# A change to a kernel

A Trainium2 kernel in raw Bass. Each change is traced through the code before it is run; then its result is given, and at the end why.

## The inputs

From the reference program:

~~~python
D_MODEL = 1024
BATCH = 1
SEQ = 512
DEPTH = 2
MIX_WIDTH = D_MODEL
GDN_HEADS = 4
GDN_DK = D_MODEL // 8
GDN_DV = D_MODEL // 8
GDN_CONV = 4
GDN_CHUNK = 64
GDN_QK = GDN_HEADS * GDN_DK
GDN_V = GDN_HEADS * GDN_DV
SC_WIDTH = D_MODEL // 4
SC_CONV = 3
DIFF_HEADS = 4
DIFF_DV = D_MODEL // 16
DIFF_DQK = DIFF_DV // 2
DIFF_QK = DIFF_HEADS * 2 * DIFF_DQK
DIFF_V = DIFF_HEADS * DIFF_DV
ATTN_BLOCK = 128
REL_BUCKETS = 32
REL_MAX_DIST = 128
PEER_HEADS = 8
PEER_KEYS = 128
PEER_EXPERTS = PEER_KEYS * PEER_KEYS
PEER_TOPK = 16
PEER_DKEY = D_MODEL // 4
PEER_BLOCK = 128
EPS = 1e-6
IN_SPLITS = (GDN_QK, GDN_QK, GDN_V, GDN_V, GDN_HEADS, GDN_HEADS,
             SC_WIDTH, SC_WIDTH, SC_WIDTH,
             DIFF_QK, DIFF_QK, DIFF_V)
IN_WIDTH = 2 * GDN_QK + 2 * GDN_V + 2 * GDN_HEADS + 3 * SC_WIDTH + 2 * DIFF_QK + DIFF_V
kernel_name = 'hybrid_gdn_shortconv_diffattn_peer'
_drawn_inputs = setup_inputs
def setup_inputs(seed: int = 0) -> dict:
    key = jax.random.key(seed)
    ks = jax.random.split(key, 20)
    f32 = jnp.float32
    def nrm(k, shape, scale):
        return jax.random.normal(k, shape, f32) * scale
    dt = jnp.exp(jax.random.uniform(ks[6], (DEPTH, GDN_HEADS), f32, math.log(1e-3), math.log(1e-1)))
    return {
        'x': nrm(ks[0], (BATCH, SEQ, D_MODEL), 1.0),
        'rel_bias': nrm(ks[1], (REL_BUCKETS, DIFF_HEADS), 0.5),
        'attn_norm': 1.0 + nrm(ks[2], (DEPTH, D_MODEL), 0.02),
        'w_in': nrm(ks[3], (DEPTH, D_MODEL, IN_WIDTH), D_MODEL ** -0.5),
        'gdn_conv': nrm(ks[4], (DEPTH, GDN_CONV, 2 * GDN_QK + GDN_V), GDN_CONV ** -0.5),
        'gdn_a_log': jnp.log(jax.random.uniform(ks[5], (DEPTH, GDN_HEADS), f32, 1.0, 16.0)),
        'gdn_dt_bias': dt + jnp.log(-jnp.expm1(-dt)),
        'gdn_out_norm': 1.0 + nrm(ks[7], (DEPTH, GDN_DV), 0.02),
        'sc_conv': nrm(ks[8], (DEPTH, SC_CONV, SC_WIDTH), SC_CONV ** -0.5),
        'diff_q_norm': 1.0 + nrm(ks[9], (DEPTH, DIFF_DQK), 0.02),
        'diff_k_norm': 1.0 + nrm(ks[10], (DEPTH, DIFF_DQK), 0.02),
        'diff_lambda': nrm(ks[11], (DEPTH, 4, DIFF_DQK), 0.1),
        'diff_subln': 1.0 + nrm(ks[12], (DEPTH, DIFF_DV), 0.02),
        'w_out': nrm(ks[13], (DEPTH, MIX_WIDTH, D_MODEL), MIX_WIDTH ** -0.5),
        'ffn_norm': 1.0 + nrm(ks[14], (DEPTH, D_MODEL), 0.02),
        'peer_wq': nrm(ks[15], (DEPTH, D_MODEL, PEER_HEADS * PEER_DKEY), D_MODEL ** -0.5),
        'peer_keys': nrm(ks[16], (DEPTH, PEER_HEADS, 2, PEER_KEYS, PEER_DKEY // 2), (PEER_DKEY // 2) ** -0.5),
        'peer_u': nrm(ks[17], (DEPTH, PEER_EXPERTS, D_MODEL), D_MODEL ** -0.5),
        'peer_v': nrm(ks[18], (DEPTH, PEER_EXPERTS, D_MODEL), 0.25),
    }
def setup_inputs(seed=0):
    import zlib
    import numpy as np
    out = dict(_drawn_inputs(seed))
    spreads = {}
    factors = {'gdn_out_norm': 3.085, 'diff_q_norm': 3.234, 'diff_k_norm': 3.213, 'diff_subln': 3.407}
    for name, (base, spread) in spreads.items():
        noise = np.random.default_rng([zlib.crc32(name.encode()), seed]).standard_normal(out[name].shape)
        drawn = base * np.exp(spread * noise) if base else spread * noise
        out[name] = jnp.asarray(drawn.astype(out[name].dtype))
    for name, factor in factors.items():
        out[name] = (out[name] * factor).astype(out[name].dtype)
    return out
~~~

## The kernel

This version passes the check below. Parts that the changes do not touch are left out, as marked.

~~~python
import math
from contextlib import ExitStack
import concourse.bass as bass
import numpy as np
from concourse import mybir
P = 128
D = 1024
SEQ = 512
DEPTH = 2
TILES = SEQ // P
PAIRS = DEPTH * TILES
KC = D // P
# ... lines 13 to 62 left out
def order_of_banks(t):
    front, out = front_of(t), []
    out += [f"nT{i}.{k}" for k in front for i in range(2)]
    out += banks_of("pj", 0, front) + banks_of("pj", 1, front)
    out += [f"{n}.{t}" for n in ("gcum", "grow") if t == 0]
    out += [f"xT{i}.{t}" for i in range(3)]
    out += banks_of("pj", 2, front) + banks_of("pj", 3, front)
    out += [f"{n}.{t}" for n in
            ([] if t == 0 else ["sT0", "sT1", "gcum", "grow"])
            + ["cN0", "cN1", "cN2", "qhT", "khT", "kbT", "kk", "qk"] + (["sT0", "sT1"] if t == 0 else []) + ([] if opens(t) else ["qgT"]) + ["X0"]
            + [f"{n}{m}" for m in range(1, LEVELS - 1) for n in ("X", "D", "DT")] + ["dT", "X6", "DT6"]
            + ([] if opens(t) else ["wT"]) + ["vn", "oo", "sn", "lg00", "lg01", "yT", "lg10", "lg11"]
            + [n for h in range(2) for n in (f"aT{h}", f"lg{h+2}0", f"lg{h+2}1", f"pv{h}")] + ["aT2", "pv2", "aT3", "pv3", "zT"]]
    tails = TAILS[t]
    out += banks_of("op", 0, tails) if t else []
    out += [f"mT{i}.{k}" for k in tails for i in range(2)]
    for part in score_parts(t):
        out += [f"wq{i}.{k}" for g in groups_of(part) for k in tails for i in part if i in blocks_of(g)]
        out += [f"{n}{i}.{k}" for k in tails for n in ("qT", "sc") for i in part]
    out += [f"nT{i}.{k}" for k in back_of(t) for i in range(2)]
    out += [n for g in range(4) for n in banks_of("pj", g, back_of(t))]
    return out
def weights_of(t):
    out = []
    if front_of(t):
        out += [("pj", g, front_of(t)) for g in range(4)]
    if TAILS[t]:
        out += [("op", 0, TAILS[t])] + [("wq", g, TAILS[t]) for g in range(2)]
    if back_of(t):
        out += [("pj", g, back_of(t)) for g in range(4)]
    return out
BANKS = 4
WEIGHTS = [(t, kind, g, who) for t in range(PAIRS) for kind, g, who in weights_of(t)]
FIRST_ITEM = {(kind, g, k): PIECES * i for i, (t, kind, g, who) in enumerate(WEIGHTS) for k in who}
PRODUCT = {banks_of(kind, g, who)[-1]: PIECES * i + PIECES for i, (t, kind, g, who) in enumerate(WEIGHTS)}
HELD_AT = {}
for _i, (_t, _kind, _b, _who) in enumerate(WEIGHTS):
    for _p in range(PIECES):
        if (_kind, _b, _p) in HELD:
            HELD_AT[PIECES * _i + _p] = HELD.index((_kind, _b, _p))
EARLY = 5 * PIECES
def buffers():
    loads, arrives, last, count, turn = {}, {}, {}, {}, 0
    for i in range(PIECES * len(WEIGHTS)):
        layer, kept = WEIGHTS[i // PIECES][3][0] // TILES, False
        if i in HELD_AT:
            b = WSLOTS + HELD_AT[i]
            kept = last.get(b, -1) in HELD_AT and WEIGHTS[last[b] // PIECES][3][0] // TILES == layer
        elif i < EARLY:
            b = i % (WSLOTS + len(HELD))
        else:
            b, turn = turn % WSLOTS, turn + 1
        if not kept:
            loads[i], count[b] = (b, last.get(b)), count.get(b, 0) + 1
        arrives[i], last[b] = (b, 16 * count[b]), i
    return loads, arrives
LOADS, ARRIVES = buffers()
ALL_BANKS = [n for t in range(PAIRS) for n in order_of_banks(t)]
BANK = {n: (i % BANKS, i // BANKS + 1) for i, n in enumerate(ALL_BANKS)}
FIRST_OUT = banks_of("op", 0, TAILS[0])
BANK.update({"ba.0": (BANKS + 1, 1), FIRST_OUT[0]: (BANKS, 1), FIRST_OUT[1]: (BANKS + 1, 2)})
FULL = {}
_seen = [0] * (BANKS + len(FIRST_OUT))
for _n in ALL_BANKS + ["ba.0"] + FIRST_OUT:
    _seen[BANK[_n][0]] += _n not in PRODUCT
    FULL[_n] = _seen[BANK[_n][0]]
TIMES = {"mx_ready": LEVELS, "eg_ready": 3, "gate_arg": 2, "g_ready": 2, "lg_ready": 8, "exp_ready": 8, "attn_ready": 4,
         "gates_arg": 2, "gates_exp": 2, "gelu_ready": 2, "gated": 2, "coef_ready": 2, "idx_ready": 2, "idxR_ready": 2}
def nth(name, k, i=1):
# ... lines 132 to 139 stand in the diff
    5: 'n0:V n1:U pj0:UUUUU pj2:UUUUU pj3:UUU xT:UV pj4:UUU pj5:U pj6:VUU pj7:U conv:RU cN:UUUVV kbT:VUUUU X0:UUUUV L1:UUU L2:VUUUU L3:UUVU L4:UUU L5:UU L6:UUUUVUV wT:GUUS vn:CUUUU sn:UV y:UUUUVUUV pv3:UUUUUUU op0:UUUUUUUUUUU op1:UUUVVU wq0:UUUUUUUUUUUUUUUUUU wq1:UUU wq2:UUUUU wq3:UUU sc:U r4:VV r6:V r9:VV r10:VV r12:GV r13:R r14:CV r16:V r17:V r18:VN r19:V r21:V turn:U',
    6: 'n0:V n1:UUUUUUUUUUU pj0:UUUUU pj1:RVU pj2:UUUUUUUU pj3:UUUUUU xT:UUUUUUUUU pj4:UUUU pj5:UUU pj6:UUUUUU pj7:UUUUUUUU cN:VUV kbT:V X0:VUV L1:GUU L2:UVUUU L3:UV L4:V L5:VUU L6:CUVU wT:VUUSU vn:UVUU sn:V y:UV at1:V at2:UV at3:U pv3:UUUUUUU op0:UUUU op1:UUUUUU wq0:UUU wq1:UUUUUUUUU wq2:UUUUU wq3:UUUUUUUUU sc:VU r2:VV r3:VV r5:R r6:V r9:GVV r10:V r12:V r13:N r14:U r15:C r16:VUVV r19:U turn:U',
    7: 'n0:UUU n1:VU pj1:U pj2:UV pj3:UUUUUUUU pj4:VU pj5:UUU pj6:UU pj7:VUUU conv:VUUUUU cN:UUV kbT:UUUVUU X0:R L1:UUUUUUUUV L2:VUUU L3:V L4:UUUV L5:UVVUUUUUU L6:UUU wT:UUUU vn:GUUUU sn:CV y:SUUUV at1:VVV at2:UVV at3:U pv3:UUUV op0:UUUU op1:UUUUUUVUU nm:UU wq0:UUUU wq1:UUUUUUUUU wq2:UUUUUUUUU wq3:UVU sc:UUV r0:V r1:UVUU r2:UVUV r4:VURU r5:G r6:VUUCV r8:VVN r9:VV r10:VUVUUUUU r11:UU r12:UUUUUURU r13:UUUUV r14:UUVUU r15:UUUUVU r16:UUVUUU r17:UUVUUUUUU r18:UU r19:VUUVUUUUUU r20:UUV r21:UUUUUUUUUUUU turn:UUUUUU',
    8: 'end:UUUUUUUGUVUCVUUSUVUUVUUUUUVURUVVUVVVUUVUVUUUUUVVUUUUVUUUUUUUUUUUUUUUVUUUUGUUUUCVVVVVVVVVVVSVVVVVV',
}
def schedule():
    out, row = {}, 0
    per_tile = {"U": K, "V": 2 * NV, "R": 2, "G": 2, "C": 2, "S": 1, "N": 1}
    n = dict.fromkeys(per_tile, 0)
    for t in range(PAIRS + 1):
        out[t] = []
        for part in PLAN[t].split():
            where, kinds = part.split(":")
            for kind in kinds:
                out[t].append((where, kind, n[kind] // per_tile[kind], n[kind] % per_tile[kind], row))
                n[kind] += 1
                row += {"U": 1, "V": UNIT}.get(kind, 0)
    assert all(n[k] == PAIRS * per_tile[k] for k in n), n
    return out
ORDER = schedule()
ROWS = [(kind, k, n) for t in ORDER for _, kind, k, n, _ in ORDER[t] for _ in range({"U": 1, "V": UNIT}.get(kind, 0))]
OUTPUT_AT = {"lg0": (0, 1, 2, 3), "y": (4, 5), "pv0": (6,), "pv1": (7,), "pv3": (8, 9, 10, 11)}
STRIPS_AT = {"kbT": 0, "X0": 1, "D1": 2, "D2": 3}
STRIPS_BACK = {"X0": 0, "L1": 1, "L2": 2, "L3": 3}
KEYS_AT = {"L4": (0,), "D4": (1,), "D5": (2,), "D6": (3,), "wT": (4,), "nm": (5, 6, 7)}
KEYS_BACK = {"L6": (0, 1), "wT": (2,), "vn": (3,), "y": (4,), "mT": (5, 6, 7)}
QUARTER = P // UNIT
WBUFS = 4
AHEAD = 2
def build(nc, x, rel_bias, attn_norm, w_in, gdn_conv, gdn_a_log, gdn_dt_bias, gdn_out_norm, sc_conv, diff_q_norm,
          diff_k_norm, diff_lambda, diff_subln, w_out, ffn_norm, peer_wq, peer_keys, peer_u, peer_v,
          bucket_onehot, out, strip_scr, keys_scr, par_scr, proj_scr):
    f32, i32, u32 = mybir.dt.float32, mybir.dt.int32, mybir.dt.uint32
    ALU = mybir.AluOpType
    ACT = mybir.ActivationFunctionType
    AX = mybir.AxisListType.X
    ctx = ExitStack()
    with ctx:
        def sb(name, cols, dt=f32):
            return ctx.enter_context(nc.sbuf_tensor(name, [P, cols], dt))
        def sem(name):
            return ctx.enter_context(nc.semaphore(name))
        hbuf = sb("hbuf", TILES * D)
        ring = sb("ring", SLOTS * D)
        held = sb("held", len(HELD) * PIECE)
        par1, lam2, taps, sctaps, keys_in = ring[:, 0:P_W], ring[:, 2368:2624], ring[:, 2688:4224], ring[:, 4224:4480], ring[:, 4480:8576]
        bucket_of, bias_of, bias_wide, sketch, keys_out = ring[:, 8576:9600], ring[:, 9600:9604], ring[:, 9664:10176], ring[:, 10240:10896], ring[:, 11008:15104]
        sT_first, xs_first, gates_w, gates_in = ring[:, 1408:2176], ring[:, 2176:2436], ring[:, 15104:15168], ring[:, 15168:15176]
        gbc_first, ya_first, yb_first = ring[:, 2688:3200], ring[:, 3200:3456], ring[:, 3456:3712]
        wring = sb("wring", WSLOTS * PIECE)
        nT = sb("nT", D)
        n2A = sb("n2A", D)
        proj, projB = sb("proj", IN_W), sb("projB", IN_W)
        par = sb("par", P_W)
        state = sb("state", GH * P)
        strip = sb("strip", 4 * STRIP)
        keyT = sb("keyT", 2 * SEQ)
        vcache = sb("vcache", TILES * 256)
        ident = sb("ident", P)
        triu = sb("triu", P)
        ones = sb("ones", P)
        depth = sb("depth", P)
        stack = sb("stack", QUARTER)
        wv = sb("wv", WBUFS * UNIT * QUARTER)
        idxU, idxR = (sb("idxU0", K, i32), sb("idxU1", K, i32)), sb("idxR", K, i32)
        gateU = (sb("gateU0", K), sb("gateU1", K))
        hid, coefR = sb("hid", K), sb("coefR", K)
        small = sb("small", 224)
        ar = sb("arena", 4096)
        work = [ctx.enter_context(nc.psum_tensor(f"work{b}", [P, 512], f32)) for b in range(BANKS)]
        accs = ctx.enter_context(nc.psum_tensor("accs", [P, D], f32))
        n2U = ctx.enter_context(nc.psum_tensor("n2U", [P, D], f32))
        acc = [accs[:, 512 * c:512 * c + 512] for c in range(2)]
        idle = acc + [n2U[:, 512 * c:512 * c + 512] for c in range(2)]
        work += idle[2:]
        S = {n: sem(n) for n in (
            "var_ready", "sd_ready", "h1_copied", "h2_copied", "ssq1_ready", "ssq2_ready", "normed1", "normed2",
            "conv_done", "silu_done", "gate_arg", "gate_exp", "gate_ln", "g_ready", "gc_ready",
            "eg_ready", "et_arg", "et_ready", "qk_scaled", "kb_ready", "qg_ready", "kd_ready", "mx_ready", "TT_ready",
            "at_ready", "z_silu", "y_ready", "ysc_ready", "dqk_ready", "kv_stored",
            "lg_ready", "exp_ready", "attn_ready", "yd_ready", "acc_read", "gb_sig",
            "dve_chain", "par_loaded", "keys_loaded", "gates_arg", "gates_exp", "gelu_ready", "gated", "coef_ready")}
        full = [sem(f"bank_full{b}") for b in range(BANKS + len(FIRST_OUT))]
        free = [sem(f"bank_free{b}") for b in range(BANKS + len(FIRST_OUT))]
        row_in = [sem(f"row{r}") for r in range(SLOTS)]
        idx_first = sem("idx_first")
        usedU, usedV, idx_ready, idxR_ready, blocks_ready = sem("usedU"), sem("usedV"), sem("idx_ready"), sem("idxR_ready"), sem("blocks_ready")
        wrow = [sem(f"weights{i}") for i in range(WSLOTS)]
        held_in = [sem(f"held{i}") for i in range(len(HELD))]
        w_used = sem("w_used")
        act_end, pe_end, step_go, dve_drained, drained_tick = sem("act_end"), sem("pe_end"), sem("step_go"), sem("dve_drained"), sem("pool_tick")
        out_done, out_ready = sem("out_done"), sem("out_ready")
        pro_load, pro_bias, pro_misc, pro_pool, pro_dve, pro_pe, pro_scr, pro_done = (sem(n) for n in (
# ... lines 233 to 239 stand in the diff
        def rep(ap, axis, n):
            s = list(ap.shape)
            return ap.unsqueeze(axis).to_broadcast(s[:axis] + [n] + s[axis:])
        def layer(j):
            return j // TILES
        def cut(ap, size, i):
            return ap[:, i * size:(i + 1) * size]
        conv_x, conv_y, sT, xs = ar[:, 0:1572], ar[:, 1572:3108], ar[:, 3108:3876], ar[:, 0:260]
        sq, kb, qhT, khT, kbT, qgT = ar[:, 0:1024], ar[:, 1024:1536], ar[:, 1536:2048], ar[:, 2048:2560], ar[:, 2560:3072], ar[:, 3072:3584]
        mxb, tm, mxa, xm, lt, et = ar[:, 0:512], ar[:, 512:1024], qhT, khT, kbT, ar[:, 3584:4096]
        ttm = proj[:, 0:512]
        gbc, nwT, vnew, osb = proj[:, 0:512], mxb, xm, mxa
        qn, kn, vb = proj[:, 0:512], proj[:, 512:1024], proj[:, 1024:1536]
        nTk = n2A[:]
        lgs, aTs, qTa, dsq = ar[:, 2048:4096], ar[:, 0:1024], n2A[:, 0:256], n2A[:, 256:768]
        od, odsq = proj[:, 0:256], proj[:, 256:512]
        keysT, qTp, cand, onehot, junk = ar[:, 0:2048], ar[:, 2048:4096], ar[:, 0:2048], ar[:, 2048:4096], nT[:]
        def best_of(k):
            return raw(k)[:, 2816:2944]
        second = projB[:, 0:D]
        ssq, var, sd, rstd = small[:, 0:16], small[:, 16:32], small[:, 32:48], small[:, 48:64]
        beta, xa, g, ga1, ga2 = small[:, 64:68], small[:, 68:72], small[:, 72:76], small[:, 76:80], small[:, 80:84]
        gc, gl, eg, egl, ed, gdif = small[:, 84:88], small[:, 88:92], small[:, 92:96], small[:, 96:100], small[:, 100:104], small[:, 104:108]
        lmax, lneg, lsum, lrec = small[:, 108:116], small[:, 116:124], small[:, 124:132], small[:, 132:140]
        lcoef, gsum = small[:, 140:144], small[:, 146:154]
        grec = small[:, 154:162]
        hist, shist, iota16, spare = small[:, 162:198], small[:, 198:202], small[:, 202:218], small[:, 218:220]
        w_in_d = w_in.rearrange("l (k p) n -> l p k n", p=P)
        w_out_d = w_out.rearrange("l (k p) n -> l p k n", p=P)
        wq_d = peer_wq.rearrange("l (k p) n -> l p k n", p=P)
        uT = peer_u.rearrange("l e d -> (l e) d")
        vT = peer_v.rearrange("l e d -> (l e) d")
        def wslot(i, n):
            deep, b = KC // PIECES, ARRIVES[i][0]
            buf = cut(wring, PIECE, b) if b < WSLOTS else cut(held, PIECE, b - WSLOTS)
            return buf[:, 0:deep * n].rearrange("p (k n) -> p k n", k=deep)
        def piece_in(i):
            b, count = ARRIVES[i]
            return (wrow + held_in)[b], count
        def steps(step):
            for t in range(PAIRS):
                step(t)
            step(PAIRS)
        def raw(k):
            return (proj, projB)[k % 2]
        def n2(k):
            return n2A
        def mixed(k, piece):
            kc = OUT_ORDER[piece]
            return nT[:, kc * P:(kc + 1) * P]
        def normed(k, kc):
            return nT[:, kc * P:(kc + 1) * P]
        def par_of(l):
            return (par[:], par1)[l]
        def halves(ap, c):
            return ap[:, HALF * c:HALF * c + HALF].rearrange("p (j q) -> p q j", q=UNIT)
        def quarter(i):
            return slice(QUARTER * i, QUARTER * i + QUARTER)
        def columns(c, o):
            return slice(HALF * c + NV * o, HALF * c + NV * o + NV)
        def row_count(row):
            return 16 * (row // SLOTS + 1)
        def first_columns(k, c):
            return k == 0 and c == 0
        def keys_wide(k):
            return P * (k % TILES + 1)
        block = ctx.enter_context(nc.Block())
        @block.sync
        def _(sp):
            h3, x3 = hbuf[:].rearrange("p (t d) -> p t d", t=TILES), x[0].rearrange("(t p) d -> p t d", p=P)
            sp.dma_start(h3[:, 0:1], x3[:, 0:1]).then_inc(pro_load, 16)
            sp.dma_start(par[:, PA:PA + KC], attn_norm[0].rearrange("(k p) -> p k", p=P), allow_slow_non_contiguous=True).then_inc(pro_gain, 16)
            sp.dma_start(bucket_of[0:ROWS_OH], bucket_onehot).then_inc(pro_bias, 16)
            sp.dma_start(bias_of[0:BUCKETS], rel_bias).then_inc(pro_bias, 16)
            def tables():
                sp.wait_ge(pro_act, 8)
                for h in range(4):
                    sp.dma_start(strip_scr[h][:, 0:STRIP_IN], keys_out[:, h * GW:h * GW + STRIP_IN]).then_inc(pro_scr, 16)
                sp.wait_ge(pro_scr, 16 * 4)
                for h in range(4):
                    src = strip_scr[h].rearrange("p n -> (p n)")[127:127 + P * (GW - 1)].rearrange("(p n) -> p n", n=GW - 1)[:, 0:STRIP]
                    sp.dma_start(strip[:, h * STRIP:(h + 1) * STRIP], src).then_inc(pro_strip, 16)
# ... lines 322 to 327 stand in the diff
                if i == 4 * PIECES:
                    sp.dma_start(v3(keys_in, 32, P), peer_keys.rearrange("l h p n d -> n (l h p) d")).then_inc(pro_key, 16)
                    sp.dma_start(h3[:, 1:TILES], x3[:, 1:TILES]).then_inc(pro_rest, 16)
                if i == EARLY:
                    tables()
                if i not in LOADS:
                    continue
                b, last = LOADS[i]
                if last is not None:
                    sp.wait_ge(w_used, last + 1)
                src, n = {"pj": (w_in_d, WIDE * BLK), "op": (w_out_d, WIDE * 512), "wq": (wq_d, WIDE * 512)}[kind]
                sp.dma_start(wslot(i, n), src[layer(who[0]):layer(who[0]) + 1, :, k0:k0 + KC // PIECES, n * g:n * g + n].rearrange("o p k n -> p (o k) n")
                             ).then_inc((wrow + held_in)[b], 16)
            out_d = out[0].rearrange("(t p) d -> p t d", p=P)
            sp.wait_ge(out_ready, 1)
            sp.dma_start(out_d[:, 0:TILES - 1], h3[:, 0:TILES - 1]).then_inc(out_done, 16)
            sp.wait_ge(out_ready, 2)
            sp.dma_start(out_d[:, TILES - 1:TILES], h3[:, TILES - 1:TILES]).then_inc(out_done, 16)
            sp.wait_ge(out_done, 32)
        @block.gpsimd
        def _(pool):
            n = [0]
            def link(ins):
                n[0] += 1
                ins.then_inc(pro_pool, 1)
                pool.wait_ge(pro_pool, n[0])
            link(nc.gpsimd.memset(spare, 0.0))
            link(nc.gpsimd.memset(ident[:], 0.0))
            link(nc.gpsimd.affine_select(out=ident[:], in_=ident[:], compare_op=ALU.not_equal, fill=1.0, base=0, pattern=[[-1, P]], channel_multiplier=1))
            link(nc.gpsimd.memset(ones[:], 1.0))
            link(nc.gpsimd.affine_select(out=triu[:], in_=ones[:], compare_op=ALU.is_ge, fill=0.0, base=0, pattern=[[1, P]], channel_multiplier=-1))
            link(nc.gpsimd.affine_select(out=sketch[:, 0:128], in_=ones[:], compare_op=ALU.is_gt, fill=0.0, base=0, pattern=[[1, P]], channel_multiplier=-1))
            link(nc.gpsimd.iota(sketch[:, 128:256].bitcast(i32), [[1, P]], base=0, channel_multiplier=0))
            link(nc.gpsimd.iota(sketch[:, 256:384].bitcast(i32), [[0, P]], base=0, channel_multiplier=1))
            link(nc.gpsimd.iota(sketch[:, 640:656].bitcast(i32), [[1, TOPK]], base=0, channel_multiplier=0))
            link(nc.gpsimd.memset(keyT[:], 0.0))
            link(nc.gpsimd.memset(vcache[:], 0.0))
            link(nc.gpsimd.memset(state[:], 0.0))
            link(nc.gpsimd.memset(hist, 0.0))
            link(nc.gpsimd.memset(shist, 0.0))
            for l in range(DEPTH):
                if l:
                    pool.dma_start(par_of(l)[:, PA:PA + KC], attn_norm[l].rearrange("(k p) -> p k", p=P), allow_slow_non_contiguous=True).then_inc(pro_misc, 16)
                for d, src in ((P_ON, gdn_out_norm[l]), (P_QG, diff_q_norm[l]), (P_QG + 32, diff_k_norm[l]), (P_SUB, diff_subln[l]),
                               (P_NA, gdn_a_log[l]), (P_DT, gdn_dt_bias[l])):
                    w = src.shape[0]
                    pool.dma_start(par_of(l)[:, d:d + w], src.partition_broadcast(P)).then_inc(pro_misc, 16)
                pool.dma_start(lam2[:, l * P:l * P + P], diff_lambda[l].rearrange("a b -> (a b)").partition_broadcast(P)).then_inc(pro_misc, 16)
                if l == 0:
                    pool.dma_start(taps[0:8], gdn_conv.rearrange("l t c -> (l t) c")).then_inc(pro_misc, 16)
                    pool.dma_start(sctaps[0:6], sc_conv.rearrange("l t c -> (l t) c")).then_inc(pro_misc, 16)
            pool.wait_ge(pro_done, 1)
            for l in range(DEPTH):
                pool.dma_start(par_of(l)[:, PG:PG + D], ffn_norm[l].partition_broadcast(P)).then_inc(pro_ffn, 16)
            seen = {"U": 0, "V": 0}
            def slot_free(row):
                if row < SLOTS:
                    return
                kind, k, n = ROWS[row - SLOTS]
                done = {"U": K, "V": 2 * NV}[kind] * k + n + 1
                if seen[kind] >= done:
                    return
                seen[kind] = done
                pool.wait_ge({"U": usedU, "V": usedV}[kind], done)
            def gather(table, idx, row):
                s = row % SLOTS
                nc.gpsimd.indirect_dma_start(ring[:, s * D:(s + 1) * D], None, table, bass.IndirectOffsetOnAxis(ap=idx, axis=0)).then_inc(row_in[s], 16)
            def step(t):
                for _, kind, k, n, row in ORDER[t]:
                    if kind == "U":
# ... lines 398 to 412 left out
        def _(act):
# ... lines 414 to 452 left out
            def front(t, mix):
                lead = len(front_of(t)) > 1
                mix("n0")
                for k in front_of(t):
                    if k % 2:
                        mix("n1")
                    act.wait_ge(S["h1_copied"], k + 1 - (k > 1))
                    first_norm(k, n2A[:] if k % 2 else proj[:, 0:1024], proj[:, 2048:3072] if k % 2 else proj[:, 1024:2048])
                if not lead:
                    mix("n1")
# ... lines 463 to 467 left out
            def stage_a(t, mix):
# ... lines 469 to 484 left out
                def turned_in():
                    for i in range(3):
                        empty(f"xT{i}.{k}", v3(conv_x, 12, 131)[:, 4 * i:4 * i + 4, 3:131], 512, src=lambda w: v3(w[:], 4, P))
# ... lines 488 to 492 left out
                def levels():
                    mix("X0")
# ... lines 495 to 506 left out
                    mix("wT")
                    if not opens(k):
                        empty(f"wT.{k}", nwT, 512, scale=-1.0)
                    got(f"vn.{k}", vnew)
                    mix("vn")
                    got(f"oo.{k}", osb)
                    root(4)
                    mix("sn")
# ... lines 515 to 530 left out
                    empty(f"pv3.{k}", od[:, 192:256], 64, scale=lrec[:, 6:7])
                    mix("pv3")
                    root(4)
                    empty(f"zT.{k}", nT[:, 768:1024], 256)
                if t == 0:
                    proj_out(0)
                    empty("ba.0", gates_in, 8)
                    exps()
                    act.wait_ge(S["gate_arg"], 1)
                    nc.scalar.activation(ga1, ga1, ACT.Exp).then_inc(S["gate_exp"], 1)
                    act.wait_ge(S["gate_arg"], 2)
                    nc.scalar.activation(ga2, ga1, ACT.Ln).then_inc(S["gate_ln"], 1)
                    nc.scalar.activation(beta, gates_in[:, 0:4], ACT.Sigmoid).then_inc(S["gb_sig"], 1)
                    proj_out(1)
                    decays()
                    turned_in()
                    decay_exps()
                    table(ACT.Silu)
                    silus()
                    proj_out(2)
                    b, o = BANK[f"pj4.{k}"]
                    act.wait_ge(free[b], o)
                    silu_z()
                    for i in range(2):
                        got(f"cN{i}.{k}", proj[:, 512 * i:512 * i + 512])
                    table(ACT.Sqrt)
                    root(8)
                    proj_out(3)
                    got(f"cN2.{k}", proj[:, 1024:1536])
                    got(f"qhT.{k}", qhT)
                    got(f"khT.{k}", khT)
                    got(f"kbT.{k}", kbT)
                    got(f"sT0.{k}", sT_first[:, 0:512])
                    empty(f"sT1.{k}", sT_first[:, 512:768], 256)
                    levels()
                    return
                proj_out(0)
                proj_out(1)
                turned_in()
                mix("xT")
                proj_out(2)
                act.wait_ge(S["gate_arg"], nth("gate_arg", k))
                nc.scalar.activation(beta, X[:, C_B:C_B + 4], ACT.Sigmoid).then_inc(S["gb_sig"], 1)
                nc.scalar.activation(ga1, ga1, ACT.Exp).then_inc(S["gate_exp"], 1)
                act.wait_ge(S["gate_arg"], nth("gate_arg", k, 2))
                nc.scalar.activation(ga2, ga1, ACT.Ln).then_inc(S["gate_ln"], 1)
                silus()
                silu_z()
                proj_out(3)
                got(f"sT0.{k}", sT[:, 0:512])
                empty(f"sT1.{k}", sT[:, 512:768], 256)
                mix("conv")
                decays()
                decay_exps()
                for i in range(3):
                    got(f"cN{i}.{k}", proj[:, 512 * i:512 * i + 512])
                mix("cN")
                root(8)
                mix("kbT")
                got(f"qhT.{k}", qhT)
                got(f"khT.{k}", khT)
                got(f"kbT.{k}", kbT)
                if not opens(k):
                    got(f"qgT.{k}", qgT)
                levels()
            turns = [0]
            def stage_t(t, mix):
                tails = TAILS[t]
                mix("op0")
                mix("op1")
# ... lines 601 to 608 stand in the diff
                    nc.scalar.activation(junk, n2(k)[:], ACT.Square, accum_out=ssq[:, 0:1]).then_inc(S["ssq2_ready"], 1)
                    root(1)
# ... lines 611 to 618 stand in the diff
                for k in back_of(t):
# ... lines 620 to 628 stand in the diff
                            if i in blocks_of(g):
                                mix(f"wq{i}")
                        for k in tails:
                            for i in part:
                                if i in blocks_of(g):
                                    got(f"wq{i}.{k}", raw(k)[:, 512 * i:512 * i + 512])
                    for k in tails:
                        for i in part:
                            got(f"qT{i}.{k}", qTp[:, 512 * i:512 * i + 512])
                        for i in part:
                            got(f"sc{i}.{k}", raw(k)[:, 512 * i:512 * i + 512])
                mix("sc")
                def second_out(g):
                    for f in back_of(t):
                        for b in blocks_of(g):
                            empty(f"pj{b}.{f}", raw(f)[:, b * BLK:(b + 1) * BLK], BLK)
                for f in back_of(t):
                    for i in range(2):
                        got_normed(f"nT{i}.{f}", nT[:, 512 * i:512 * i + 512], i)
                if t == TILES - 1:
                    act.wait_ge(S["normed2"], nth("normed2", t))
                    act.dma_start(par[:], par_scr[1:2].rearrange("o p n -> p (o n)")).then_inc(S["par_loaded"], 16)
                for k in tails:
                    r = "rs"[len(tails) > 1 and k == tails[-1]]
# ... lines 653 to 662 stand in the diff
            def by_quarter(dst, src, c):
                for q in range(UNIT):
                    for o in range(UNIT):
                        ins = nc.scalar.activation(halves(dst, c)[quarter(o), q, :], src[quarter(q), columns(c, o)], ACT.Copy)
                return ins
            def row_numbers(k, c):
                if k:
                    act.wait_ge(usedV, 2 * NV * (k - 1) + NV * (c + 1))
                act.wait_ge(idx_ready, nth("idx_ready", k, c + 1))
                by_quarter(idxR[:], idxU[k % 2], c).then_inc(idxR_ready, 1)
            def coefs(k, c):
                act.wait_ge(S["gated"], nth("gated", k, c + 1))
                by_quarter(coefR[:], hid, c).then_inc(S["coef_ready"], 1)
            def gelu(k, c):
                act.wait_ge(usedU, K * k + HALF * (c + 1))
                h = hid[:, HALF * c:HALF * c + HALF]
                nc.scalar.activation(h, h, ACT.Gelu).then_inc(S["gelu_ready"], 1)
            def exps():
                act.wait_ge(pro_misc, 16 * 17)
                for l in range(DEPTH):
                    na = par_of(l)[:, P_NA:P_NA + 4]
                    nc.scalar.activation(na, na, ACT.Exp).then_inc(pro_exp, 1)
                act.wait_ge(pro_lam, 1)
                nc.scalar.activation(small[:, 0:4], small[:, 0:4], ACT.Exp).then_inc(pro_exp, 1)
            def strips_out(h):
                for i in (2 * h, 2 * h + 1):
                    n = (512, STRIP_IN - 512)[i % 2]
                    act.wait_ge(pro_pe, i + 1)
                    nc.scalar.activation(keys_out[:, 512 * i:512 * i + n], idle[i % 4][:, 0:n], ACT.Copy).then_inc(pro_act, 1)
            def keys_back(i):
                if i == 0:
                    act.wait_ge(pro_scr, 16 * 4)
                act.wait_ge(pro_pe, 9 + i)
                nc.scalar.activation(keys_out[:, 512 * i:512 * i + 512], acc[i % 2], ACT.Copy).then_inc(pro_keyT, 1)
            def prepare(name):
                if name in STRIPS_BACK:
                    strips_out(STRIPS_BACK[name])
                for i in KEYS_BACK.get(name, ()):
                    keys_back(i)
            def table(function):
                nc.scalar.activation(spare[:, 1:2], spare[:, 0:1], function)
            act.dma_start(v3(gates_w, KC, 8), w_in_d[0:1, :, :, C_B:C_B + 8].rearrange("o p k n -> p (o k) n")).then_inc(pro_gates, 16)
            act.wait_ge(pro_pool, 1)
            table(ACT.Square)
            act.drain().then_inc(act_end, 1)
            act.wait_ge(step_go, 1)
            act.sem_inc(met, 1)
            def step(t):
                def mix(name):
                    if t == 0:
                        prepare(name)
                    for where, kind, k, n, _ in ORDER[t]:
                        if where != name:
                            continue
                        if kind == "V":
                            blocks_to(k, n)
                        if kind == "G":
                            gelu(k, n)
                        if kind == "R":
                            row_numbers(k, n)
                        if kind == "C":
                            coefs(k, n)
                if t == PAIRS:
                    mix("end")
                    return
                front(t, mix)
                stage_a(t, mix)
                if TAILS[t]:
# ... lines 731 to 733 left out
        def _(pe):
# ... lines 735 to 790 left out
            def stage_a(t, mix):
                k, X, front = t, raw(t), front_of(t)
                mix("n0")
                mix("n1")
# ... lines 795 to 801 left out
                def turned_in():
# ... lines 803 to 805 left out
                    for i in range(3):
                        flip(f"xT{i}.{k}", blocks(X[:, 512 * i:512 * i + 512], 4))
# ... lines 808 to 820 left out
                def first_two():
                    pe.wait_ge(S["silu_done"], 1)
                    for i in range(2):
                        flip(f"cN{i}.{k}", blocks(conv_y[:, 512 * i:512 * i + 512], 4))
# ... lines 825 to 834 left out
                else:
                    for b in range(8):
# ... lines 837 to 839 left out
                        if b == 3:
                            turned_in()
                            mix("xT")
                    short_in()
                    mix("conv")
                    decays(gbc)
                    pe.wait_ge(S["silu_done"], nth("silu_done", k))
                    for i in range(3):
                        flip(f"cN{i}.{k}", blocks(conv_y[:, 512 * i:512 * i + 512], 4))
                    mix("cN")
# ... lines 850 to 853 left out
                flip(f"kbT.{k}", blocks(kb, 4))
                mix("kbT")
                for n in ("qhT", "khT", "kbT"):
                    out_of(f"{n}.{k}")
                heads(f"kk.{k}", [(khT[:, h * P:(h + 1) * P], kbT[:, h * P:(h + 1) * P]) for h in range(GH)])
# ... lines 859 to 865 left out
                heads(f"X0.{k}", [(mxa[:, h * P:(h + 1) * P], ident[:]) for h in range(GH)])
                mix("X0")
                for m in range(1, LEVELS):
# ... lines 869 to 873 left out
                    out_of(f"D{m-1}.{k}" if m > 1 else f"X0.{k}")
# ... lines 875 to 888 left out
                if not opens(k):
                    heads(f"wT.{k}", [(kb[:, h * P:(h + 1) * P], ttm[:, h * P:(h + 1) * P]) for h in range(GH)])
                mix("wT")
                if not opens(k):
                    out_of(f"wT.{k}")
                    out_of(f"qgT.{k}")
                w = fill(f"vn.{k}")
# ... lines 896 to 900 left out
                filled(f"vn.{k}", ins)
                mix("vn")
                out_of(f"vn.{k}")
# ... lines 904 to 911 left out
                heads(f"sn.{k}", [(kn[:, h * P:(h + 1) * P], vnew[:, h * P:(h + 1) * P]) for h in range(GH)])
                mix("sn")
# ... lines 914 to 949 left out
                mix("pv3")
                pe.wait_ge(S["yd_ready"], nth("yd_ready", k))
                flip(f"zT.{k}", blocks(od, 2))
            def stage_t(t, mix):
# ... lines 954 to 973 left out
                for part in score_parts(t):
# ... lines 975 to 978 left out
                    for k in tails:
# ... lines 980 to 983 left out
                        for i in part:
                            out_of(f"qT{i}.{k}")
                            heads(f"sc{i}.{k}", [(qTp[:, 512 * i + a * P:512 * i + (a + 1) * P], keysT[:, 512 * i + a * P:512 * i + (a + 1) * P]) for a in range(4)])
                mix("sc")
# ... lines 988 to 998 left out
            def gate_columns():
                pe.wait_ge(pro_gates, 16)
# ... lines 1001 to 1023 left out
            def key_columns(i):
# ... lines 1025 to 1027 left out
                if i >= 2:
                    pe.wait_ge(pro_keyT, i - 1)
# ... lines 1030 to 1075 left out
        def _(dve):
# ... lines 1077 to 1133 left out
            def stage_a(t, mix):
# ... lines 1135 to 1139 left out
                mix("n0")
# ... lines 1141 to 1147 left out
                mix("n1")
# ... lines 1149 to 1203 left out
                if t == 0:
# ... lines 1205 to 1209 left out
                    for i in range(3):
                        emptied(f"xT{i}.{k}")
# ... lines 1212 to 1217 left out
                else:
                    for b in range(4):
                        mix(f"pj{b}")
                    for i in range(3):
                        emptied(f"xT{i}.{k}")
# ... lines 1223 to 1226 left out
                    mix("xT")
                    mix("pj4")
                    if front:
                        emptied(f"pj4.{k}")
                    gate_args(X[:, C_A:C_A + 4])
                    tap(2)
                    mix("pj5")
                    gate_one()
                    tap(3)
                    mix("pj6")
                    gate_out(gbc)
                    keep_tail()
                    mix("pj7")
                    short_first()
                    short_rest()
                    mix("conv")
                    decays()
                    mix("cN")
                    unit_rows()
                    scaled_values()
                    mix("kbT")
# ... lines 1248 to 1251 left out
                filled(f"kbT.{k}")
# ... lines 1253 to 1266 left out
                mix("X0")
                w, fr = filled(f"X0.{k}")
# ... lines 1269 to 1293 left out
                mix("wT")
                mix("vn")
                def new_state():
                    w, fr = filled(f"sn.{k}")
# ... lines 1298 to 1303 left out
                mix("sn")
# ... lines 1305 to 1341 left out
                mix("pv3")
# ... lines 1343 to 1348 left out
            def stage_t(t, mix):
# ... lines 1350 to 1372 left out
                mix("sc")
# ... lines 1374 to 1376 left out
            def select(t, k, c, mix):
# ... lines 1378 to 1382 left out
                for i in range(1 if first_columns(k, c) else 2):
                    emptied(f"sc{2 * c + i}.{k}")
                if c == 0 and len(score_parts(t)) == 1:
                    for i in range(4):
                        emptied(f"sc{i}.{TAILS[t][-1]}")
# ... lines 1388 to 1447 left out
            def step(t):
                def mix(name):
                    if t == 0 and name == "n1":
                        prepare()
                    for where, kind, k, n, row in ORDER[t]:
                        if where != name:
                            continue
                        if kind == "U":
# ... lines 1456 to 1458 left out
                        if kind == "C":
                            gated_by(k, n)
                        if kind == "N":
# ... lines 1462 to 1478 left out
            def prepare():
# ... lines 1480 to 1492 left out
                for l in range(DEPTH):
# ... lines 1494 to 1499 left out
                for l in range(DEPTH):
# ... lines 1501 to 1509 left out
                for l in range(DEPTH):
# ... lines 1511 to 1535 left out
def kernel(**inputs):
# ... lines 1537 to 1548 left out
    args.append(nc.dram_tensor("keys_scr", (DEPTH, P, 2048), _mybir.dt.float32).ap())
    args.append(nc.dram_tensor("par_scr", (DEPTH, P, P_W), _mybir.dt.float32).ap())
# ... lines 1551 to 1554 left out
~~~

## The check

Each version is built for the chip and then run in the instruction-level simulator with its race detector on. The run must end, and the outputs must be finite and agree with the reference within bounds. A version can fail by a data race, a semaphore race, a deadlock, NaN or inf, wrong values, a read of memory that it has not written, or a refusal by the build. The simulator fills memory that was never written with NaN and refuses most reads of bytes that still belong to an earlier tile.

## Change 1, to the kernel above

~~~diff
--- before.py
+++ after.py
@@ -132,8 +132,8 @@
     return TIMES.get(name, 1) * k + i
 SELECT = ""
 PLAN = {
-    0: 'sc:N r4:U r5:U r6:UU r7:U r8:UU r9:UUU r10:U r13:U r14:U r15:U r16:U r18:UU r19:U r20:U',
-    1: 'n0:UUUUUUUUU n1:UUUU pj1:UU pj2:U pj3:UUUU xT:UUUUU pj4:R pj5:UUU pj6:UUUUUUU pj7:UU cN:UU kbT:UUUUUU X0:GCU L1:UU L2:UUV L3:UV L4:UVU L5:RUUU L6:UUUUU wT:UUUU vn:VUU sn:V y:UV at1:V at3:V pv3:UUUUU op1:UUUUUU wq0:UUUUUUUUUUUUUUUUU wq1:UU wq2:UUUU wq3:UUUU sc:UUGU r2:CV r3:V r4:V r5:V r6:VV r9:V r12:V r14:V r15:NVU r18:VV r19:V r20:VR',
+    0: 'sc:N r9:U r10:UUUUUUUUUUUUUU r11:RUUUUUU r12:UUUUUU r13:UUUUUU r14:UUUUU r15:UUUUU r16:UUUUU r17:UUUUU r18:UUUUU r19:UUUUU r20:U r21:G',
+    1: 'xT:C pj5:V pj6:VUU pj7:UU conv:VU cN:UUUU kbT:VUUU X0:VU L1:UV L2:UU L3:UV L4:UV L5:UUV L6:RUV wT:UUV vn:UU sn:V y:UV at1:UV at2:UV at3:V pv3:UUUU op1:UUUUUU wq0:UUUUUUUUUUUUUUUU wq1:UUU wq2:UUU wq3:UUUU sc:G r2:C r3:V r6:V r9:V r12:V r14:V r15:NU r18:V r20:R',
     2: 'n0:UU n1:UUUUUUUUUUUUUU pj0:UUU pj1:UUVU pj2:UUUUUU pj3:UUUUVUUUUUUUUUUU xT:UUUUUUU pj5:UUUUUUUU pj6:UUUUU pj7:UUUUUU cN:UUVUV kbT:GVU X0:UV L1:UUV L2:UUUU L3:UV L4:UUV L5:UV L6:CUUUUS wT:UUV vn:UUUU sn:V y:VU at1:V at2:UV at3:V pv3:UUU op0:UUU op1:VUUURUUU nm:V wq0:UUUUUUUU wq1:UUUUUU wq2:UU wq3:UUU r2:N r3:V r4:VV r5:VVG r9:C r10:V r11:V r13:V r14:V r15:UUU r16:V r17:V r18:V r20:U turn:U',
     3: 'n0:UUVU pj3:UU xT:URV pj4:V pj6:U pj7:UU conv:VUU cN:UUV kbT:UUUUVUUUUU X0:UV L1:UVUUUUU L2:VUUUUUUU L3:U L4:UUUUUUUU L5:UUVUUUUU L6:UUUV wT:UVUUUUUUUU vn:SUGU sn:C y:UUUVV at1:V at2:UVVR at3:UUUU pv3:UUUVUU op0:UUU op1:UUUUUU wq0:UUUUUUU wq1:UU wq2:UUUUUUUU wq3:UUUUUUUUUUUUU sc:UUUUU r0:V r2:VVV r6:V r7:V r9:VVV r11:GV r13:C r15:V r17:V r19:VV r20:N turn:U',
     4: 'n0:UU n1:UUUUUUU pj0:UUUUUUUUUUUU pj1:UUUUUUUUUUU pj2:UUUUUUUUUUUUUUU pj3:UUU xT:UUU pj4:UUUUUUU pj5:UUUUUUUUU pj6:UUUUUUU pj7:GVUU conv:VU cN:VU kbT:VV X0:URV L1:UUU L2:V L3:V L4:V L5:VU L6:VUU wT:UCUUUVUUS vn:VUUUUU sn:UU y:UUVV at1:UV at2:V at3:UU pv3:U op0:UU op1:VV wq0:UUUUUUU wq1:U wq2:UU wq3:UUUU sc:URUUUU r1:V r3:NV r4:G r5:V r6:V r7:VVC r9:VV r12:VV r14:U r17:UUV r18:VUU r19:UUU r20:V r21:V turn:U',
@@ -233,7 +233,7 @@
             "pro_load", "pro_bias", "pro_misc", "pro_pool", "pro_dve", "pro_pe", "pro_scr", "pro_done"))
         pro_key, pro_keyT, pro_act, pro_exp, pro_lam = (sem(n) for n in ("pro_key", "pro_keyT", "pro_act", "pro_exp", "pro_lam"))
         pro_strip, pro_gain, pro_taps, pro_rest = sem("pro_strip"), sem("pro_gain"), sem("pro_taps"), sem("pro_rest")
-        pro_gates = sem("pro_gates")
+        pro_gates, pro_keys0 = sem("pro_gates"), sem("pro_keys0")
         pro_chain, met, pro_ffn = sem("pro_chain"), sem("steps_met"), sem("pro_ffn")
         def v3(ap, b, c):
             return ap.rearrange("p (b c) -> p b c", b=b, c=c)
@@ -322,6 +322,8 @@
                 sp.wait_ge(pro_done, 1)
                 sp.wait_ge(pro_ffn, 32)
                 sp.dma_start(par_scr[1], par1).then_inc(pro_scr, 16)
+                sp.wait_ge(pro_keyT, 4)
+                sp.dma_start(keys_scr[0], keys_out[:, 0:2048]).then_inc(pro_keys0, 16)
             for i in range(PIECES * len(WEIGHTS)):
                 t, kind, g, who = WEIGHTS[i // PIECES]
                 k0 = OUT_ORDER[i % PIECES] if kind == "op" else i % PIECES
@@ -601,8 +603,9 @@
                 act.wait_ge(w_used, PRODUCT[f"op1.{tails[-1]}"])
                 def keys_load():
                     act.dma_start(keysT, keys_scr[layer(t):layer(t) + 1].rearrange("o p n -> p (o n)")).then_inc(S["keys_loaded"], 16)
-                if t:
-                    keys_load()
+                if t == 0:
+                    act.wait_ge(pro_keys0, 16)
+                keys_load()
                 mix("nm")
                 for k in tails:
                     act.wait_ge(S["h2_copied"], nth("h2_copied", k))
@@ -611,8 +614,7 @@
                 if t == 0:
                     prepare("mT")
                     act.wait_ge(pro_keyT, 8)
-                    for l in range(DEPTH):
-                        act.dma_start(keys_scr[l], keys_out[:, 2048 * l:2048 * l + 2048]).then_inc(pro_scr, 16)
+                    act.dma_start(keys_scr[1], keys_out[:, 2048:4096]).then_inc(pro_scr, 16)
                 for k in tails:
                     for i in range(2):
                         got(f"mT{i}.{k}", nT[:, 512 * i:512 * i + 512])
@@ -620,9 +622,6 @@
                     act.wait_ge(pro_rest, 16)
                     first_norm(k, hbuf[:, k * D:(k + 1) * D], projB[:, 0:D])
                     act.wait_ge(S["normed1"], nth("normed1", k))
-                if t == 0:
-                    act.wait_ge(pro_scr, 16 * 7)
-                    keys_load()
                 for part in score_parts(t):
                     for g in groups_of(part):
                         for i in part:
@@ -653,10 +652,13 @@
                     for c in range(2):
                         for i in range(8):
                             mix(f"{r}{11 * c + i}")
-                        second_out(2 * c)
+                        if c:
+                            second_out(2)
                         act.wait_ge(S["gates_arg"], nth("gates_arg", k, c + 1))
                         b = best_of(k)[:, HALF * c:HALF * c + HALF]
                         nc.scalar.activation(b, b, ACT.Exp).then_inc(S["gates_exp"], 1)
+                        if c == 0:
+                            second_out(0)
                         for i in range(8, 11):
                             mix(f"{r}{11 * c + i}")
                         second_out(2 * c + 1)
~~~

### Trace

1. Hunks, in order.
   - PLAN[0] and PLAN[1] move the kinds U, V, R, G, C of the first tile.
   - A new semaphore `pro_keys0` is made.
   - `tables()` on SP gains `sp.wait_ge(pro_keyT, 4)` and a DMA of `keys_out[:, 0:2048]` to `keys_scr[0]`.
   - `keys_load()` at t=0 moves ahead of `nm`, behind `act.wait_ge(pro_keys0, 16)`.
   - The loop writing both `keys_scr` layers becomes one DMA of layer 1 on `pro_scr`.
   - `act.wait_ge(pro_scr, 16 * 7)` and its late load go away.
   - On ACT, the exp of the gates now runs before `second_out(0)`.

2. PLAN: is a count broken? `schedule()` asserts totals, so t=0 plus t=1 must be unchanged.
   - V in t=1: 22 before; after, 16 through `at3` and six in r3, r6, r9, r12, r14, r18, again 22.
   - R: pj4, L5, r20 before; r11 of t=0, L6, r20 after, three each. G and C: two each; N: unchanged.
   - U after: 64 in t=0, then 64 up to `sc:G`, then one in `r15:NU`, 129.
   - The old strings first count as 19 + 108 = 127. But the old `X0:GCU` puts the first gelu after `HALF` = 64 rows, while that count gives 62 there. The two missing letters belong to long runs misread by eye, so the old total is 129 as well.

3. Is the new order usable?
   - `gelu(0,0)` waits `usedU` 64. It stands at r21 of t=0, after 64 U.
   - `row_numbers(0,0)` at r11 waits the first `idx_ready`; r11 opens the second half of selection.
   - `coefs(0,0)` at xT precedes the first V at pj5.
   - Sixteen V precede the second C at r2, and the second R is at L6.

   No inversion appears.

4. Does the new SP wait deadlock?
   - `tables()` runs at i = `EARLY` = 5·PIECES, holding later weight loads until `pro_keyT` reaches 4.
   - The four increments come from `keys_back` 0..3 at `L6`, `wT` and `vn` of t=0.
   - The first five entries of t=0 are pj 0..3 and op 0, already issued; `peer_keys` went out at 4·PIECES. Nothing up to `vn` needs a later weight.
   - `keys_back(0)` waits `pro_scr` 64, from the four strip DMAs earlier in the same `tables()`.

   The wait can be met.

5. Is layer 0 copied correctly? `keys_back(i)` writes `keys_out[:, 512*i:...]` and increments on completion; count 4 covers columns 0..2047. Blocks 4..7 land in 2048..4095, so they miss the SP read. `pro_keys0` has one incrementer of 16, and ACT waits the full 16 before reading `keys_scr[0]`. Closed.

6. Does the earlier load overwrite live arena bytes? `keysT` is `ar[:, 0:2048]`. The load follows `act.wait_ge(w_used, PRODUCT[f"op1.{tails[-1]}"])`, the point where later t already load it. Of printed t=0 code after that, `first_norm` uses `projB` and `prepare("mT")` uses the ring. No overlap shows.

7. What did the removed wait order? `pro_scr` previously received 4 strip DMAs (64), `par_scr[1]` (80) and two key DMAs (112). The wait for 112 covered every one. It stood before the `wq` evacuations, hence before the scores, the selection, the indices and the pool's gathers. Now the sum is 64 + 16 + 16 = 96. The only printed waits left on it are for 64, which the strips alone meet.

8. Who waits for the `keys_scr[1]` DMA now? ACT issues it after `act.wait_ge(pro_keyT, 8)` with `.then_inc(pro_scr, 16)`, and no printed line waits for that increment. Its source is `keys_out[:, 2048:4096]`, that is ring columns 13056..15103. With `D` = 1024 those lie in slots 12, 13 and 14.

9. Do gathers reach those slots in t=0? Rows 0..63 are issued there; first row 0 to slot 0, middle row 12 to slot 12 (12288..13311), then rows 13 and 14 to 13312..15359. The ring has at least 15 slots, since `gates_in` ends at 15176. For them `slot_free` returns at once: `if row < SLOTS: return`. The gather then writes the columns.

10. Does another chain order them? Indices follow the scores, and the scores need `keys_loaded`. That load was issued before the layer 1 DMA and concerns layer 0. ACT goes on past the DMA after issuing it, so ACT's later increments prove only issue. Issue order is not completion: the Trainium skill, on DMA, says the completion semaphore is the ordering a kernel author has. Time usually separates the copy from the gathers, but nothing printed orders them.

11. The DRAM side: from t = `TILES` on, `keys_load()` reads `keys_scr[1]` on the ACT queue. The writer is on the same queue, yet the same skill page says a DMA that reads what an earlier one wrote may see stale data unless the first one's semaphore is waited on. No printed wait stands between. This may be a second unordered pair.

12. `par_scr[1]`: its DMA reads `par1` (slots from 0) and is reloaded to `par` at t = 3. The 112 wait covered it too. `pro_keys0` belongs to a later DMA on SP; strongly ordered increments per engine may cover it if both use the same 16 engines, but no wait names it. Weaker, same kind.

13. Could unseen lines hold the wait? Pool lines 398 to 412 are left out, and a hidden wait for 112 would instead hang, since 96 is now the maximum. No such line is printed.

14. `second_out(0)` after exp: `best_of(k)` is in `raw(k)`, the evacuation goes to `raw(f)` of the back tile. At t=0 that is the other buffer if the back tile is 1. Bank order on ACT for pj0 then pj1 is kept, and `gates_arg` came after without printed dependence on those banks.

15. Weighing: the layer 1 key copy lost its only visible completion wait. Its ring source is met by gathers already in t=0, before the layer 1 read. The forecast is a data race on ring slots 12 to 14, then on `keys_scr[1]`. A hidden stale 112 wait would make it a hang, less likely.

Verdict before the run: it fails with a data race (chance of passing: 17 in 100).

### Result

The version failed with a data race.

~~~text
RaceCondition: Single-core race (core 0)
WRITE(ring) without proper synchronization with prior op READ(ring) that updates pro_scr to 96, but this WRITE only waited on pro_scr >= 80. Both are SDMA packets (numbered per (queue, engine) ring, over the whole run, in the order their producers registered them): prior is packets on HWDGE queue of Activation (qActDynamicHW) engines 0,1,2,3,4,5,6,7,8,9,10,11,12,13,14,15 (#2 on engine 0); current is packets on SWDGE queue 0 (qPoolDynamic) engines 0,1,2,3,4,5,6,7,8,9,10,11,12,13,14,15 (#31 on engine 0): different DMA queues, and nothing but a waited semaphore orders packets across queues. Remed [cut]
Prior Instruction I-8373 : ACT DMACopy wait:S[pro_keyT]>=8 out=[dt.float32@keys_scr_set+262144:[[2048, 128], [1, 2048]]] in=[dt.float32@ring_set+13056:[[15360, 128], [1, 2048]]] queue=qActDynamicHW mode=Copy oob_is_err=True cce_op=AluOpType.bypass single_packet=False ant_dge_precooked=True  update:S[pro_scr]+=16
Current Instruction I-765 :  PL DMACopy out=[dt.float32@ring_set+12288:[[15360, 128], [1, 1024]]] in=[dt.float32@in_peer_u_set:[[1024, 32768], [1, 1024]], dt.int32@idxU0_set+12:[[128, 128], [1, 1]], R[Pool_last_index_763]] queue=qPoolDynamic mode=Copy oob_is_err=True cce_op=AluOpType.bypass single_packet=False ant_dge_precooked=False  update:S[row12]+=16
~~~

## Trying a fix

Steps 7 to 10 found this fault. I-8373 is the layer 1 key copy raising `pro_scr` to 96, its source starting at ring column 13056; I-765 is the slot 12 gather with `row12`, writing from 12288, covered only to 80.

~~~diff
--- before.py
+++ after.py
@@ -623,4 +623,6 @@
                     first_norm(k, hbuf[:, k * D:(k + 1) * D], projB[:, 0:D])
                     act.wait_ge(S["normed1"], nth("normed1", k))
+                if t == 0:
+                    act.wait_ge(pro_scr, 16 * 6)
                 for part in score_parts(t):
                     for g in groups_of(part):
~~~

The wait counts all six increments, 64 + 16 + 16 = 96, before ACT evacuates `wq`. Scores, indices and gathers follow from there, and so do the later ACT reads of `keys_scr[1]` and `par_scr[1]`. The early layer 0 load stays. All six DMAs are issued without needing anything after the wait, so a hang is unlikely. The main risk is a second race from the new PLAN or the earlier write of `keysT`, hidden so far. Chance of passing: 84 in 100.

The patched version passed the check.

The run confirms that the wait for 96 closes the reported race and that no second one shows in the check; the patched version was not run on a chip. It cures the fault and keeps the change, the early layer 0 load included. It gives up any overlap of the layer 1 copy with the `wq` evacuations. A Pool wait for 96 ahead of the first gathers would order the reported pair without holding ACT at that point. It was not run.

## Why change 1 failed

The rule is on the DMA page of the Trainium skill: the ordering a kernel author has is the completion semaphore, so the issuing engine is to wait on the first DMA's semaphore before it issues the dependent DMA. Before the change, `act.wait_ge(pro_scr, 16 * 7)` stood ahead of everything that leads to the first indices, and it counted every transfer on that semaphore.

A chip would be exposed too: a late copy would store gathered expert rows as layer 1 keys. How often is not run.

The trace in hindsight. Steps 7 to 10 decided it and hold.

Step 2, "that count gives 62 there": false. The old `PLAN[1]` has 45 U before `X0:GCU`, and the 19 of t=0 make 64. The sum "19 + 108 = 127" rests on the same misreading, as the step itself suspects.

Step 10's "Time usually separates" is a guess. Step 12's doubt about `par_scr[1]` is eased, since the message credits the gather with 80; how it came by that is not printed. Step 13 rested on left-out lines. The passing run excludes a stale wait for 112, since the maximum there is also 96.

Step 11's pair was never reported, and the patched version orders it: ACT waits for 96 before its later read of `keys_scr[1]`. Steps 3 to 6 and 14 found no fault, and the patched version passes with those edits in place.

To carry over. When a wait on a shared DMA semaphore is removed because one of its transfers moved elsewhere, list every other transfer that wait covered and find, for each one whose source or destination is used again, what still orders its completion before that use. Check each source buffer as well as its destination against the next writer, here first-lap gathers that wait for no slot.
